# A change to a kernel

A Trainium2 kernel in raw Bass. Each change is traced through the code before it is run; then its result is given, and at the end why.

## The inputs

From the reference program:

~~~python
D_MODEL = 2048
BATCH = 1
SEQ = 256
DEPTH = 2
CHUNK = 64
Q_BLOCK = 128
ROPE_THETA = 10000.0
EPS = 1e-6
NEG_INF = -1e30
N_BRANCH = 4
BRANCH_WIDTH = 512
A_GROUPS = 4
A_GROUP_W = 128
A_WIDTH = A_GROUPS * A_GROUP_W
A_BLOCK = 128
B_HEADS = 4
B_Q_RANK = 512
B_KV_RANK = 256
B_NOPE = 128
B_ROPE = 64
B_V = 128
B_WIDTH = B_HEADS * B_V
C_HEADS = 4
C_HEAD_DIM = 128
C_WIDTH = C_HEADS * C_HEAD_DIM
C_IDX_HEADS = 8
C_IDX_DIM = 64
C_TOPK = 256
D_HEADS = 8
D_KV_HEADS = 2
D_HEAD_DIM = 64
D_WIDTH = D_HEADS * D_HEAD_DIM
D_WINDOW = 128
D_WINDOW_CHUNKS = D_WINDOW // CHUNK
IN_WIDTH = sum(w for _, w in IN_SPLITS)
kernel_name = "chunk_causal_hybrid_gated_parallel_mixers"
_drawn_inputs = setup_inputs
def setup_inputs(seed: int = 0) -> dict:
    key = jax.random.key(seed)
    ks = jax.random.split(key, 16)
    f32 = jnp.float32
    def nrm(k, shape, scale):
        return jax.random.normal(k, shape, f32) * scale
    return {
        "x": nrm(ks[0], (BATCH, SEQ, D_MODEL), 1.0),
        "pre_norm_g": 1.0 + nrm(ks[1], (DEPTH, D_MODEL), 0.02),
        "w_in": nrm(ks[2], (DEPTH, D_MODEL, IN_WIDTH), D_MODEL ** -0.5),
        "a_ln_g": 1.0 + nrm(ks[3], (DEPTH, A_WIDTH), 0.02),
        "a_w_s": nrm(ks[4], (DEPTH, A_GROUPS, A_BLOCK, A_BLOCK), A_BLOCK ** -0.5),
        "a_b_s": 1.0 + nrm(ks[5], (DEPTH, A_GROUPS, A_BLOCK), 0.02),
        "b_q_norm_g": 1.0 + nrm(ks[6], (DEPTH, B_Q_RANK), 0.02),
        "b_kv_norm_g": 1.0 + nrm(ks[7], (DEPTH, B_KV_RANK), 0.02),
        "b_w_uq": nrm(ks[8], (DEPTH, B_Q_RANK, B_HEADS, B_NOPE + B_ROPE), B_Q_RANK ** -0.5),
        "b_w_ukv": nrm(ks[9], (DEPTH, B_KV_RANK, B_HEADS, B_NOPE + B_V), B_KV_RANK ** -0.5),
        "c_ik_norm_g": 1.0 + nrm(ks[10], (DEPTH, C_IDX_DIM), 0.02),
        "d_sinks": nrm(ks[11], (DEPTH, D_HEADS), 0.5),
        "w_branch": nrm(ks[12], (DEPTH, N_BRANCH, BRANCH_WIDTH, D_MODEL), BRANCH_WIDTH ** -0.5),
        "w_out": nrm(ks[13], (DEPTH, D_MODEL, D_MODEL), D_MODEL ** -0.5),
        "post_norm_g": 1.0 + nrm(ks[14], (DEPTH, D_MODEL), 0.02),
    }
def setup_inputs(seed=0):
    import zlib
    import numpy as np
    out = dict(_drawn_inputs(seed))
    spreads = {}
    factors = {'a_ln_g': 3.243, 'a_b_s': 2.791, 'b_q_norm_g': 8.0, 'b_kv_norm_g': 6.114, 'd_sinks': 8.0}
    for name, (base, spread) in spreads.items():
        noise = np.random.default_rng([zlib.crc32(name.encode()), seed]).standard_normal(out[name].shape)
        drawn = base * np.exp(spread * noise) if base else spread * noise
        out[name] = __import__('jax').numpy.asarray(drawn.astype(out[name].dtype))
    for name, factor in factors.items():
        out[name] = (out[name] * factor).astype(out[name].dtype)
    return out
~~~

## The kernel

This version passes the check below. Parts that the changes do not touch are left out, as marked.

~~~python
from contextlib import ExitStack
import numpy as np
import concourse.bass as bass
from concourse import mybir
F32 = mybir.dt.float32
F32R = mybir.dt.float32r
BF16 = mybir.dt.bfloat16
I32 = mybir.dt.int32
ALU = mybir.AluOpType
ACT = mybir.ActivationFunctionType
AX_X = mybir.AxisListType.X
P = 128
# ... lines 13 to 16 left out
N_BRANCH, BW = 4, 512
BKT = BW // P
A_GROUPS = 4
B_HEADS, B_NOPE, B_ROPE, B_V = 4, 128, 64, 128
# ... lines 21 to 25 left out
N_SEL = SEQ // 4
D_HEADS, D_KV, D_DIM = 8, 2, 64
D_FIRST = SEQ - 3 * CHUNK
EPS = 1e-6
NEG = -1e30
TAKEN = -3e38
COL = {}
_at = 0
for _name, _w in (("a_u", 512), ("a_v", 512), ("a_z", 512), ("b_cq", 512), ("b_ckv", 256), ("b_kr", 64),
                  ("b_z", 512), ("c_q", 512), ("c_k", 128), ("c_v", 128), ("c_iq", 512), ("c_ik", 64),
                  ("c_iw", 8), ("c_z", 512), ("d_q", 512), ("d_k", 128), ("d_v", 128), ("d_z", 512)):
    COL[_name] = _at
    _at += _w
MIX = _at
KC = 2
NW = 512
MG = 12
MW = MIX // MG
SLOTS = 4
HALVED = 3
WARM = 10
COLUMNS = DEPTH * (KT + A_GROUPS)
CPG = KT // KC
NG = D_MODEL // NW
GATES = N_BRANCH * NG
LATENT_AT = 9
LATENT = 5
CPB = BKT // KC
CG = CPG + CPB
LATENT0 = LATENT_AT * CPG
GATE0 = MG * CPG + LATENT
OUT0 = GATE0 + GATES * CG
CHUNKS = OUT0 + NG * CPG
POOL_LO = [GATE0 + 2 * CG + 6, GATE0 + 2 * CG + 8, GATE0 + 3 * CG + 5]
assert MW * MG == MIX and MW % 2 == 0
LAT_GROUPS = 4
DR_GATE = MG + LAT_GROUPS
DR_OUT = DR_GATE + GATES
DRAINS = DR_OUT + NG
PAIRS = 2
OUT = ([(n, c) for n in range(3) for c in range(6)] + [(n, c) for n in range(3) for c in range(6, CPG)] +
       [(3, c) for c in range(CPG)])
# ... lines 68 to 74 stand in the diff
UNITS = [[g * CPG + i for g in pairs for i in PAIR_UNITS] for pairs in MIX_PAIRS]
def unit_number(l, j):
    return sum(len(units) for units in UNITS[:l]) + UNITS[l].index(j)
def unit_of(l, j):
    return j if j in UNITS[l] else j - 1 if j - 1 in UNITS[l] else None
GELU_C, GELU_S = 0.044715, float(np.sqrt(2.0 / np.pi))
PE_STEPS = (["A2", "B3k", "B3q", "B4", "B6",
             "C2", "C3", "C4", "C5", "D2", "C7", "D3", "D6a", "D6b", "out3"])
ACT_STEPS = (["ss", "gsq", "gelu", "e4", "zA", "B1", "zB", "yA", "B3k", "B3q", "B4", "zC", "zD",
              "C2", "C3", "C4", "yB", "C5", "D2", "yC", "D3", "zT0", "zT1", "yD",
              "M0", "M1", "M2", "M3"] + [f"sq{n}{t}" for n in range(3) for t in range(2)] + ["sq30", "rt0"])
ACT_LAST = ["sq31", "rt1"]
DVE_STEPS = (["rn", "garg", "A1", "Y4", "gelu", "vn", "zA", "Bn", "Bt", "A2", "yAt", "B1", "yA", "zB", "ikn", "B4max",
              "pbt", "iqt", "zC", "zD", "B6", "yBt", "cqt", "C3", "sel0", "C4", "sel1", "yB", "C5max", "dt", "pct", "D2max", "C7", "yCt",
              "zr0", "pt0", "yC", "D3max", "zr1", "pt1", "D6a", "D6b", "yD", "mt0", "mt1", "mt2", "M0", "M1", "mt3", "M2", "M3"] +
             [f"og{n}" for n in range(3)] + ["mp"])
POOL_STEPS = ["kr", "q", "c", "d"]
HEADS = [f"hT{b}" for b in range(8)]
PE_ALL = [PE_STEPS + ["hA"], HEADS[:4] + PE_STEPS]
ACT_ALL = [HEADS[1:] + ["ss", "e2"] + ACT_STEPS[1:] + ["hA0", "hA1"] + ACT_LAST, HEADS[:4] + ["ss"] + HEADS[4:] + ACT_STEPS[1:] + ACT_LAST]
DVE_ALL = [HEADS[1:] + ["rn", "Y2"] + DVE_STEPS[1:] + ["hA0", "hA1"],
           ["hT0", "hT1", "xn1", "hT2", "hT3", "xn2", "xb2", "xn3", "xb3", "rn"] + HEADS[4:] + DVE_STEPS[1:]]
POOL_ALL = [["mask"] + POOL_STEPS, POOL_STEPS]
class Steps:
    def __init__(self, sem, layers):
        self.sem, self.layers, self.n = sem, layers, 0
        self.names = [name for names in layers for name in names]
    def did(self, name):
        assert self.names[self.n] == name, (self.names[self.n], name)
        self.n += 1
        return self.sem, 1
    def at(self, layer, name):
        return sum(len(names) for names in self.layers[:layer]) + self.layers[layer].index(name) + 1
def trunk(nc, x, x_t, w_in, a_ln_g, a_w_t, b_q_norm_g, b_kv_norm_g, b_w_uq, b_w_ukv,
          c_ik_norm_g, d_sinks, w_branch, w_out, post_norm_g, tables, masks, out):
    with ExitStack() as ctx:
        def sb(name, shape, dt=F32):
            return ctx.enter_context(nc.sbuf_tensor(name, shape, dt))
        def over(name, at, shape, dt):
            return nc.alloc_sbuf_tensor_at(name, shape, dt, offset=at)
        def sem(name):
            return ctx.enter_context(nc.semaphore(name))
# ... lines 117 to 162 left out
        aw_loaded, gains_loaded, post_loaded = sem("aw_loaded"), sem("gains_loaded"), sem("post_loaded")
# ... lines 164 to 188 left out
        dve_s, pool_s = Steps(sem("dve_steps"), DVE_ALL), Steps(sem("pool_steps"), POOL_ALL)
# ... lines 190 to 195 left out
        g_ln, g_q, g_kv, g_ik, sink = (gains[:, 0:512], gains[:, 512:1024], gains[:, 1024:1280],
# ... lines 197 to 223 left out
        a_wT = rows(0, 2).rearrange("p k (h s) -> p (k h) s", h=2)
# ... lines 225 to 241 left out
        def wslot(buf, slot, shape):
            nk, n = shape
# ... lines 244 to 268 left out
        def load_residual(eng, src, n):
            c = slice(n * NW, (n + 1) * NW)
            eng.dma_start(area[:, :, c], src[0].rearrange("(t p) d -> p t d", p=P)[:, :, c]).then_inc(res_loaded[n], 16)
# ... lines 272 to 291 left out
        def _(sp):
            def move(dst, src, i, moved):
                a = i // 2
                p = slice(32 * a, 32 * (a + 1))
                blocks = src[p].rearrange("p i (kt b s) -> p i kt b s", b=4, s=32)
                for b in (2 * (i % 2), 2 * (i % 2) + 1):
                    to = dst[32 * b:32 * (b + 1)].rearrange("p i (kt a s) -> p i kt a s", a=4, s=32)
# ... lines 299 to 351 left out
            def load(l, j, src):
# ... lines 353 to 359 left out
                sp.dma_start(wslot(raw, slot, src.shape[1:]), src).then_inc(raw_loaded[slot], 16)
                moves(l, j)
            def of(w, l, k0, nk, c0, n):
                return w[bass.ds(l, 1), k0 * P:(k0 + nk) * P, bass.ds(c0, n)].rearrange("a (k p) n -> p (a k) n", p=P)
# ... lines 364 to 370 left out
            for l in range(DEPTH):
# ... lines 372 to 401 left out
                for src in (of(b_w_uq, l, 0, KC, 0, nope), of(b_w_uq, l, KC, KC, 0, nope), of(b_w_uq, l, 0, BKT, nope, rope),
                            of(b_w_ukv, l, 0, KC, 0, nope), of(b_w_ukv, l, 0, KC, nope, B_HEADS * B_V)):
                    load(l, j, src)
                    j += 1
                mix_groups(LATENT_AT, MG - LATENT_AT, LATENT0 + LATENT)
                for g2 in range(GATES // 2):
                    for h in range(2):
                        for c in range(CG):
                            j = GATE0 + h * CG + c + g2 * (2 * CG)
                            if c < CPG:
                                src = of(w_in, l, KC * c, KC, g2 * (2 * NW) + (MIX + h * NW), NW)
                            else:
                                k0 = KC * (c - CPG)
                                src = w_branch[bass.ds(l, 1), bass.ds(g2 // 2, 1), k0 * P:(k0 + KC) * P,
                                               bass.ds((g2 % 2) * (2 * NW) + h * NW, NW)].rearrange(
# ... lines 417 to 423 left out
                            load(l, j, src)
# ... lines 425 to 433 left out
        def _(pool):
            links = [0]
            def link(ins):
                links[0] += 1
                ins.then_inc(pool_link, 1)
                pool.wait_ge(pool_link, links[0])
            def rope(dst, src, cos, sin, t, heads, d, copies=1, step=None):
                def halves(ap):
                    return ap.rearrange("p (h e d) -> p h e d", h=heads, e=2)
                hd = d // 2
                a = tmp[:, 0, 0:heads * d].rearrange("p (h e d) -> p h e d", h=heads, e=2)
                b = tmp[:, 1, 0:heads * d].rearrange("p (h e d) -> p h e d", h=heads, e=2)
                c4 = cos[:, t].unsqueeze(1).unsqueeze(1).to_broadcast([P, heads, 2, hd])
                s3 = sin[:, t].unsqueeze(1).to_broadcast([P, heads, hd])
                pool.tensor_tensor(a, src, c4, ALU.mult)
                pool.tensor_tensor(b[:, :, 0], src[:, :, 1], s3, ALU.mult)
                link(pool.tensor_tensor(b[:, :, 1], src[:, :, 0], s3, ALU.mult))
                for i in range(copies):
                    pool.tensor_tensor(dst[i][:, :, 0], a[:, :, 0], b[:, :, 0], ALU.subtract)
                    last = pool.tensor_tensor(dst[i][:, :, 1], a[:, :, 1], b[:, :, 1], ALU.add)
                return last
            def split_heads(ap, heads):
                return ap.rearrange("p (h e d) -> p h e d", h=heads, e=2)
            pool.memset(tmp[:, 0, 8:16], 0.0).then_inc(act_drained, PAIRS)
            pool.memset(tmp[:, 0, 16:24], 0.0).then_inc(dve_drained, PAIRS)
            for l in range(DEPTH):
                def store(n):
                    c = slice(n * NW, (n + 1) * NW)
                    if n == 0:
                        pool.wait_ge(head_ready, l * 3)
                    else:
                        pool.wait_ge(dve_s.sem, dve_s.at(l, f"xn{n}"))
                    pool.sem_inc(pool_waited, 1)
                    pool.dma_start(out[0].rearrange("(t p) d -> p t d", p=P)[:, :, c], wide[:, :, c]).then_inc(x_stored, 16)
                if l == 0:
                    pool.wait_ge(mm_done, SLOTS + CPG)
                    pool.dma_start(mask_rows, masks).then_inc(masks_loaded, 16)
                    pool.dma_start(tabs[:], tables).then_inc(consts_loaded, 16)
                    pool.wait_ge(masks_loaded, 16)
                    pool.sem_inc(pool_waited, 1)
                    pool.tensor_copy(mask[:], mask_rows).then_inc(*pool_s.did("mask"))
                else:
                    for n in range(NG):
# ... lines 477 to 486 stand in the diff
                    if n > 0:
                        pool.wait_ge(left_lo, n)
                    h = left_sum.rearrange("p (k t) s -> p k t s", k=2)
                    link(pool.tensor_tensor(left_sum.rearrange("p f s -> p (f s)"), first.rearrange("p k s -> p (k s)").bitcast(F32),
                                            second.rearrange("p k s -> p (k s)").bitcast(F32), ALU.add))
                    pool.tensor_tensor(left_raw[:, 1], h[:, 0, 0], h[:, 0, 1], ALU.subtract)
                    link(pool.tensor_tensor(left_raw[:, 0], h[:, 0, 1], h[:, 1, 1], ALU.add))
                    link(pool.tensor_tensor(left_raw[:, 2], left_raw[:, 0], h[:, 0, 0], ALU.subtract))
                    link(pool.tensor_tensor(left_raw[:, 3], h[:, 1, 0], left_raw[:, 2], ALU.subtract))
# ... lines 496 to 504 stand in the diff
                    kr = split_heads(part("b_kr", B_ROPE, t), 1)
                    last = rope([split_heads(kr_twice[:, t, i * 64:(i + 1) * 64], 1) for i in range(2)],
                                kr, cos64, sin64, t, 1, B_ROPE, copies=2)
                    if t + 1 < TT:
                        link(last)
                last.then_inc(*pool_s.did("kr"))
                pool.wait_ge(pool_s.sem, pool_s.at(l, "kr"))
                pool.wait_ge(act_drained, l * DR_OUT + LATENT_AT + 2 + PAIRS)
                pool.wait_ge(dve_drained, l * DRAINS + LATENT_AT + 2 + PAIRS)
                for t in range(TT):
                    src = split_heads(lat_q[:, t], B_HEADS)
                    last = rope([split_heads(q_rope[:, t], B_HEADS)], src, cos64, sin64, t, B_HEADS, B_ROPE)
                    if t + 1 < TT:
                        link(last)
                last.then_inc(*pool_s.did("q"))
                pool.wait_ge(pool_s.sem, pool_s.at(l, "q"))
                pool.wait_ge(act_drained, l * DR_OUT + 14 + PAIRS)
                pool.wait_ge(dve_drained, l * DRAINS + 14 + PAIRS)
                pool.wait_ge(dve_s.sem, dve_s.at(l, "ikn"))
                for t in range(TT):
                    for name, heads, d, co, si in (("c_q", C_HEADS, C_DIM, cos128, sin128), ("c_k", 1, C_DIM, cos128, sin128),
                                                   ("c_iq", I_HEADS, I_DIM, cos64, sin64)):
                        v = split_heads(part(name, heads * d, t), heads)
                        link(rope([v], v, co, si, t, heads, d))
                    v = split_heads(part("c_ik", I_DIM, t), 1)
                    last = rope([split_heads(ik_twice[:, t, i * 64:(i + 1) * 64], 1) for i in range(2)],
                                v, cos64, sin64, t, 1, I_DIM, copies=2)
                    if t + 1 < TT:
                        link(last)
                last.then_inc(*pool_s.did("c"))
                pool.wait_ge(pool_s.sem, pool_s.at(l, "c"))
                pool.wait_ge(act_drained, l * DR_OUT + DR_GATE + PAIRS)
                pool.wait_ge(dve_drained, l * DRAINS + DR_GATE + PAIRS)
                for t in range(TT):
                    v = split_heads(part("d_q", D_HEADS * D_DIM, t), D_HEADS)
                    link(rope([v], v, cos64, sin64, t, D_HEADS, D_DIM))
                    v = split_heads(part("d_k", D_KV * D_DIM, t), D_KV)
                    twice = dk_twice[:, t].rearrange("p (h i e d) -> p i h e d", h=D_KV, i=2, e=2)
                    last = rope([twice[:, 0], twice[:, 1]], v, cos64, sin64, t, D_KV, D_DIM, copies=2)
                    if t + 1 < TT:
                        link(last)
# ... lines 546 to 555 left out
                pool.dma_start(post_g, post_norm_g[bass.ds(l, 1)].to_broadcast([P, D_MODEL])).then_inc(post_loaded, 16)
        @block.scalar
        def _(act):
            def split(l, j, jn=None):
                jn = j if jn is None else jn
                n, s = w_shape(jn), slot_of(l, jn)
                act.wait_ge(raw_loaded[s], (l * CHUNKS + j) // SLOTS * 16 + 16)
                act.wait_ge(mm_done, l * CHUNKS + j + 1)
                act.activation(wslot(w_hi, s, n), wslot(raw, s, n), ACT.Copy).then_inc(hi_done, 1)
            def form_split(l, j):
                u, n = unit_number(l, j), w_shape(j)[1]
                split(l, j)
# ... lines 568 to 576 left out
            def splits(l, a, b):
                for j in range(a, b):
                    if unit_of(l, j) is None:
                        split(l, j)
                    elif unit_of(l, j) == j:
                        form_split(l, j)
            def left_split(l, c):
                act.wait_ge(left_made, l * FORMED + c + 1)
                act.activation(left_forms[:, c, 0], left_raw, ACT.Copy).then_inc(left_hi, 1)
# ... lines 586 to 594 left out
            def drain(l, q, dst, seen, scale=1.0):
                act.wait_ge(mm_done, l * CHUNKS + seen + 1 + SLOTS)
                act.activation(dst, bank(group_bank(l, q), 0, dst.shape[-1]), ACT.Copy, scale=scale).then_inc(act_drained, 1)
            def moved_hi(l, name, moved, src, buf, scale):
                act.wait_ge(moved, l * 256 + 256)
                for i in range(2):
                    last = act.activation(yT[:, buf, 0, 2 * i:2 * i + 2].rearrange("p k s -> p (k s)"), src[:, i], ACT.Copy, scale=scale)
                last.then_inc(*act_s.did(name))
            def merged_hi(l, n, moved, src, seen):
                act.wait_ge(moved, l * 256 + 256)
                act.wait_ge(mm_done, l * CHUNKS + seen + 1 + SLOTS)
                for i in range(2):
                    k = 4 * n + 2 * i
                    last = act.activation(lhs[:, 0, k:k + 2].rearrange("p k s -> p (k s)"), src[:, i], ACT.Copy)
# ... lines 609 to 619 left out
            def gate_turned(t, b):
                dst = part("d_q", BW).rearrange("p i (k s) -> p i k s", k=2)[:, :, :, t * P:(t + 1) * P]
                act.activation(dst, bank(b).rearrange("p (i k s) -> p i k s", i=2, k=2), ACT.Copy).then_inc(*act_s.did(f"zT{t}"))
            def evac(dst, b, a=0, n=512):
                return act.activation(dst, bank(b, a, n), ACT.Copy)
# ... lines 625 to 628 left out
            for l in range(DEPTH):
# ... lines 630 to 642 left out
                def squares(part, c):
                    for t in range(TT):
                        last = act.activation(area[:, t, c], wide[:, t, c], ACT.Square, accum_out=ss[:, t, part:part + 1])
                    return last
                if l == 0:
                    n = w_shape(0)[1]
                    for k in range(KC):
                        act.wait_ge(first_loaded if k == 0 else raw_loaded[0], 16)
                        act.activation(wslot(w_hi, 0, (KC, n))[:, k], wslot(raw, 0, (KC, n))[:, k], ACT.Copy).then_inc(
                            first_hi if k == 0 else hi_done, 1)
                    act.wait_ge(first_x, 16)
                    for c in range(1, CPG):
                        act.wait_ge(xt_loaded[c], 16)
                        for k in range(KC * c, KC * (c + 1)):
                            last = act.activation(lhs[:, 0, k], xT[:, k], ACT.Copy, scale=gcol(l, k))
                        last.then_inc(*act_s.did(f"hT{c}"))
                        if c < HALVED:
                            act.wait_ge(raw_loaded[c], 16)
                            for k in range(KC):
                                act.activation(wslot(w_hi, c, (KC, n))[:, k], wslot(raw, c, (KC, n))[:, k], ACT.Copy).then_inc(
                                    first_hi if k == 0 else hi_done, 1)
                        else:
                            split(l, c)
                    act.activation(gcols[:], proj[:, 0, x_at:1024], ACT.Copy)
                else:
                    splits(l, 3, 4)
                    input_hi(0, P)
                    input_hi(1, P)
                    splits(l, 4, 6)
                    input_hi(2)
                    input_hi(3)
                    splits(l, 6, 9)
                    act.wait_ge(dve_s.sem, dve_s.at(l, "xn2"))
                    squares(0, slice(0, 3 * NW))
                    splits(l, 9, 11)
                    act.wait_ge(dve_s.sem, dve_s.at(l, "xn3"))
                    squares(1, slice(3 * NW, D_MODEL)).then_inc(*act_s.did("ss"))
                    splits(l, 11, 18)
                    moved_input_hi(0)
                    splits(l, 18, 25)
                    moved_input_hi(1)
# ... lines 684 to 694 stand in the diff
                        splits(l, j, j + 1)
                        for i in range(NG):
                            splits(l, j + 1 + i, j + 2 + i)
                            act.wait_ge(x_loaded[i], 16)
                            last = squares(i, slice(i * NW, (i + 1) * NW))
                        last.then_inc(*act_s.did("ss"))
                        splits(l, j + 5, j + 6)
                    else:
# ... lines 703 to 725 stand in the diff
                act.wait_ge(dve_drained, l * DRAINS + 3 + PAIRS)
                act.wait_ge(x_stored, l * (NG * 16))
                act.activation(gelu_arg, uv, ACT.Square).then_inc(*act_s.did("gsq"))
                j = 5 * CPG
                splits(l, j, j + 4)
                splits(l, j + 4, j + 5)
                act.wait_ge(dve_s.sem, dve_s.at(l, "garg"))
                act.activation(gelu_arg, gelu_arg, ACT.Tanh, scale=GELU_S * GELU_C).then_inc(*act_s.did("gelu"))
                splits(l, j + 5, j + 7)
                first_partial(l, 4)
                splits(l, j + 7, j + 8)
                half_tanh("zA", "a_z")
                for g in (6, 7, 8):
                    j = g * CPG
                    if g == 6:
                        splits(l, j, j + 2)
                        scaled(l, 4)
                        splits(l, j + 2, j + 4)
                        scaled(l, 5)
                    else:
                        splits(l, j, j + 4)
                        drain(l, g - 1, col(g - 1), j - 1, rn_of_tile)
                    splits(l, j + 4, j + 5)
                    splits(l, j + 5, j + 8)
                    if g == 8:
                        act.wait_ge(n_moved, l * 256 + 256)
                        for i, (buf, k) in enumerate(((0, 0), (0, 2), (1, 0))):
                            last = act.activation(yT[:, buf, 0, k:k + 2].rearrange("p k s -> p (k s)"), n_turned[:, i], ACT.Copy)
                        last.then_inc(*act_s.did("B1"))
                act.wait_ge(dve_s.sem, dve_s.at(l, "Bn"))
                half_tanh("zB", "b_z")
                j = LATENT0
                splits(l, j, j + 4)
                drain(l, 8, col(8), j - 1, rn_of_tile)
                splits(l, j + 4, j + 5)
                drain(l, 9, qnT[:, 0:2].rearrange("p k s -> p (k s)"), j + 1)
                splits(l, j + 5, j + 6)
                drain(l, 10, lat_q[:, 0], j + 2)
                splits(l, j + 6, j + 7)
                drain(l, 11, knT[:, 0:2].rearrange("p k s -> p (k s)"), j + 3)
                splits(l, j + 7, j + 8)
# ... lines 767 to 914 left out
        def _(dve):
# ... lines 916 to 922 left out
            def split(l, j, jn=None):
                jn = j if jn is None else jn
                if j in POOL_LO:
                    return
                n, s = w_shape(jn), slot_of(l, jn)
                dve.wait_ge(hi_done, l * CHUNKS + j + 1)
                dve.tensor_tensor(wslot(w_lo, s, n), wslot(raw, s, n), wslot(w_hi, s, n).bitcast(F32),
                                  ALU.subtract).then_inc(lo_done, 1)
            def form_split(l, j):
# ... lines 932 to 940 left out
                split(l, j)
# ... lines 942 to 956 left out
            def splits(l, a, b):
                for j in range(a, b):
                    if unit_of(l, j) is None:
                        split(l, j)
                    elif unit_of(l, j) == j:
                        form_split(l, j)
            def left_split(l, c):
                dve.wait_ge(left_hi, l * FORMED + c + 1)
                dve.tensor_tensor(left_forms[:, c, 1], left_raw, left_forms[:, c, 0].bitcast(F32), ALU.subtract).then_inc(left_lo, 1)
# ... lines 966 to 980 left out
            def drain(l, q, dst, seen, scale=1.0):
                dve.wait_ge(mm_done, l * CHUNKS + seen + 1 + SLOTS)
                dve.tensor_scalar(dst, bank(group_bank(l, q) + 1, 0, dst.shape[-1]), scale, None, ALU.mult).then_inc(dve_drained, 1)
# ... lines 984 to 999 left out
            def mean_square(dst, v, n):
                return dve.tensor_tensor_reduce(gate[:, 0, 0:n], v, v, 1.0 / n, EPS,
                                                ALU.mult, ALU.add, dst)
            def both(buf, i, k):
                return (buf[:, i, k:k + 2].rearrange("p k s -> p (k s)"))
            def y_turned(name, src, buf, scale):
                dve.wait_ge(act_s.sem, act_s.at(l, name))
                for i in range(2):
                    last = dve.scalar_tensor_tensor(out=both(yT[:, buf], 1, 2 * i), in0=src[:, i], scalar=scale,
                                                    in1=both(yT[:, buf], 0, 2 * i).bitcast(F32), op0=ALU.mult, op1=ALU.subtract)
                last.then_inc(*dve_s.did(name))
            def blocks_turned(dst, src):
                for t in range(TT):
                    to = dst.rearrange("p i (k t c) -> p t i k c", t=TT, c=P)[:, t]
                    last = dve.transpose(to, src[:, t].rearrange("p (i k c) -> p i k c", k=2, c=P))
                return last
            def merged_lo(l, n, src):
                dve.wait_ge(act_s.sem, act_s.at(l, f"M{n}"))
                for i in range(2):
                    k = 4 * n + 2 * i
                    last = dve.tensor_tensor(both(lhs, 1, k), src[:, i], both(lhs, 0, k).bitcast(F32), ALU.subtract)
                last.then_inc(*dve_s.did(f"M{n}"))
            def prob_blocks(dst):
                for i in range(dst.shape[1]):
                    last = dve.transpose(dst[:, i], prob[:, i * NW:(i + 1) * NW])
# ... lines 1025 to 1042 left out
            def attended(name, dst, z, b0, heads, ts):
                dve.wait_ge(pe_s.sem, pe_s.at(l, name))
                for i, t in enumerate(ts):
                    r = rinv[:, t, 0:heads].unsqueeze(2).to_broadcast([P, heads, BW // heads])
                    link(dve.tensor_tensor(dst[:, t].rearrange("p (h d) -> p h d", h=heads),
                                           bank(b0 + i).rearrange("p (h d) -> p h d", h=heads), r, ALU.mult))
                    last = dve.tensor_tensor(dst[:, t], dst[:, t], z[:, t], ALU.mult)
                last.then_inc(*dve_s.did(name))
            def gate_over_sum(name, t):
# ... lines 1052 to 1054 left out
                dve.tensor_tensor(z, z, rinv[:, t].unsqueeze(2).to_broadcast([P, D_HEADS, D_DIM]), ALU.mult).then_inc(*dve_s.did(name))
# ... lines 1056 to 1070 left out
            for l in range(DEPTH):
# ... lines 1072 to 1107 left out
                if l == 0:
# ... lines 1109 to 1113 left out
                                          ALU.subtract).then_inc(first_lo if k == 0 else lo_done, 1)
                    for k in range(KC):
                        dve.wait_ge(first_x if k == 0 else xt_loaded[0], 16)
                        dve.tensor_scalar(lhs[:, 0, k], xT[:, k], gcol(l, k), None, ALU.mult).then_inc(first_lhs, 1)
                        dve.wait_ge(first_lhs, 2 * k + 1)
                        xT_lo(k).then_inc(first_lhs, 1)
                        half_lo(0, k)
                    for c in range(1, CPG):
                        dve.wait_ge(act_s.sem, act_s.at(l, f"hT{c}"))
                        for k in range(KC * c, KC * (c + 1)):
                            last = xT_lo(k)
                        last.then_inc(*dve_s.did(f"hT{c}"))
                        if c < HALVED:
                            for k in range(KC):
                                half_lo(c, k)
                        else:
                            split(l, c)
                else:
                    splits(l, 3, 4)
                    input_lo(0, P)
                    input_lo(1, P)
                    last_group(0)
                    last_group(1).then_inc(dve_drained, 1)
                    stream(1)
                    splits(l, 4, 6)
                    input_lo(2)
                    input_lo(3)
                    splits(l, 6, 7)
                    stream(2)
                    input_blocks(2)
                    splits(l, 7, 8)
                    dve.wait_ge(dve_drained, l * DRAINS + PAIRS)
                    stream(3)
                    splits(l, 8, 9)
                    input_blocks(3)
                    splits(l, 9, 12)
                    norm()
                    splits(l, 12, 18)
                    moved_input_lo(0)
                    splits(l, 18, 25)
                    moved_input_lo(1)
                    splits(l, 25, 28)
# ... lines 1156 to 1166 stand in the diff
                    if l == 0 and g == 1:
                        splits(l, j + 4, j + 5)
                        norm()
# ... lines 1170 to 1192 stand in the diff
                    dve.wait_ge(act_s.sem, act_s.at(l, "gsq"))
                    last = dve.scalar_tensor_tensor(out=gelu_arg[:, t], in0=gelu_arg[:, t], scalar=1.0 / GELU_C, in1=uv[:, t],
                                                    op0=ALU.add, op1=ALU.mult)
                last.then_inc(*dve_s.did("garg"))
                splits(l, j + 2, j + 5)
                dve.memset(a_wT[64:128, :, 0:64], 0.0).then_inc(*dve_s.did("A1"))
                splits(l, j + 5, j + 8)
                partials(l, 4)
                j = 6 * CPG
                splits(l, j, j + 1)
                pair_drain(l, 4, 0)
                dve.wait_ge(act_s.sem, act_s.at(l, "gelu"))
                u, v = part("a_u", BW), part("a_v", BW)
                dve.scalar_tensor_tensor(out=u, in0=gelu_arg[:, :, 0:BW], scalar=1.0, in1=u, op0=ALU.add, op1=ALU.mult)
                link(dve.scalar_tensor_tensor(out=v, in0=gelu_arg[:, :, BW:2 * BW], scalar=1.0, in1=v, op0=ALU.add, op1=ALU.mult))
                for t in range(TT):
                    last = dve.bn_stats(bn[:, t], v[:, t])
                last.then_inc(*dve_s.did("gelu"))
                splits(l, j + 1, j + 2)
                pair_drain(l, 4, 1)
                splits(l, j + 2, j + 5)
                dve.wait_ge(dve_s.sem, dve_s.at(l, "gelu"))
                own_wait()
                for t in range(TT):
                    last = dve.bn_aggr(mv[:, t], bn[:, t])
                link(last)
                link(dve.tensor_scalar(ms[:, 0:2], mv[:, :, 1], 0.25, EPS, ALU.mult, ALU.add))
                link(rsqrt(2))
                link(dve.tensor_scalar(rs[:, 0:2], rs[:, 0:2], 0.5, None, ALU.mult))
                for t in range(TT):
                    last = dve.tensor_scalar(v[:, t], v[:, t], mv[:, t, 0:1], rs[:, t:t + 1], ALU.subtract, ALU.mult)
                link(last)
                dve.wait_ge(gains_loaded, l * 80 + 80)
                dve.tensor_tensor(v, v, g_ln.unsqueeze(1).to_broadcast([P, TT, BW]), ALU.mult).then_inc(*dve_s.did("vn"))
                splits(l, j + 5, j + 8)
                times_silu("zA", "a_z")
                j = 7 * CPG
                splits(l, j, j + 1)
                dve.wait_ge(dve_s.sem, dve_s.at(l, "zA"))
                cq, ckv = part("b_cq", BW), part("b_ckv", B_KV_RANK)
                dve.wait_ge(act_drained, l * DR_OUT + 5 + PAIRS)
# ... lines 1234 to 1237 left out
                for t in range(TT):
                    dve.scalar_tensor_tensor(out=cq[:, t], in0=cq[:, t], scalar=rs[:, t:t + 1], in1=g_q, op0=ALU.mult, op1=ALU.mult)
                    last = dve.scalar_tensor_tensor(out=ckv[:, t], in0=ckv[:, t], scalar=rs[:, 2 + t:3 + t], in1=g_kv, op0=ALU.mult, op1=ALU.mult)
# ... lines 1241 to 1249 left out
                bb = gcols[:, DEPTH * KT + l * A_GROUPS:DEPTH * KT + (l + 1) * A_GROUPS].unsqueeze(2).to_broadcast([P, A_GROUPS, P])
# ... lines 1251 to 1304 left out
                dve.tensor_tensor(ik, ik, g_ik.unsqueeze(1).to_broadcast([P, TT, I_DIM]), ALU.mult).then_inc(*dve_s.did("ikn"))
# ... lines 1306 to 1326 left out
                def sink_maxima(name, out_name, t):
# ... lines 1328 to 1334 left out
                    link(dve.scalar_tensor_tensor(out=mx[:, t], in0=mx[:, t], scalar=D_DIM ** -0.5, in1=sink, op0=ALU.mult, op1=ALU.max))
                    dve.tensor_tensor(ex[:, t], sink, mx[:, t], ALU.subtract)
# ... lines 1337 to 1349 left out
                def select(name, t, r0, r1):
                    width = 128 * (t + 1)
                    first, dst = idx_score[:, t, 0:width], idx_work[:, t, 0:width]
                    for r in range(r0, r1):
                        src = dst if r else first
                        own_wait()
                        link(dve.max(top[:], src))
                        own_wait()
                        link(dve.match_replace(dst, top[:], src, TAKEN))
                    if r1 == N_SEL // 8:
                        link(dve.tensor_scalar(dst, dst, TAKEN, None, ALU.not_equal))
                        dve.tensor_scalar(sel[:, t, 0:width], dst, NEG, None, ALU.mult).then_inc(*dve_s.did(name))
                def merge(G, ahead=lambda: None):
# ... lines 1363 to 1366 left out
                    for t in range(TT):
                        dst = cols[:, t] if b == 0 else gate[:, t]
                        last = dve.scalar_tensor_tensor(out=dst, in0=gate[:, t], scalar=1.0, in1=bank(2 + t), op0=ALU.add, op1=ALU.mult)
# ... lines 1370 to 1531 left out
        def _(pe):
            def chunk(l, j, jn, left, k0, nk, n, b0, first, last, begun=()):
# ... lines 1534 to 1536 left out
                for k in range(nk):
                    for t in range(TT):
                        hi, lo = (left[:, i, k0 + k, t * P:(t + 1) * P] for i in range(2))
# ... lines 1540 to 1543 left out
                for k in range(nk):
                    for t in range(TT):
                        mm = pe.matmul(bank(b0 + t, 0, n), left[:, 0, k0 + k, t * P:(t + 1) * P], wl[:, k],
                                       start=False, stop=last and k == nk - 1)
                mm.then_inc(mm_done, 1)
            def product(b, left, right, n, first, last):
                pe.matmul(bank(b, 0, n), left[0], right[0], start=first, stop=False)
                pe.matmul(bank(b, 0, n), left[1], right[0], start=False, stop=False)
                return pe.matmul(bank(b, 0, n), left[0], right[1], start=False, stop=last)
            def plain_products(l, j, c, first, last):
# ... lines 1554 to 1563 left out
                pe.wait_ge(left_lo, l * FORMED + c + 1)
# ... lines 1565 to 1584 left out
            def pair(l, a):
# ... lines 1586 to 1590 left out
                for o in PAIR_ORDER:
                    c = int(o[-1])
                    if o == "U0":
                        second_free(l, a)
                    if o[0] == "U":
                        plain_products(l, a * CPG + i, c, c == 0, c == FORMED - 1)
                        i += 2
                    elif o[0] == "T":
                        formed_products(l, a * CPG + PAIR_UNITS[c], c, c == 0, c == FORMED - 1)
# ... lines 1600 to 1604 left out
            def chunks(l, j0, left, n, b0, a, b, total=CPG):
                for c in range(a, b):
                    chunk(l, j0 + c, j0 + c, left, KC * c, KC, n, b0, c == 0, c == total - 1)
# ... lines 1608 to 1610 left out
            def turn(b, col, src):
                n = src.shape[-1]
                return pe.transpose(ps[0:n, b, col:col + P], src, ident)
            def turn_heads(b0, src, n):
                for k in range(n):
                    for t in range(TT):
                        last = turn(b0 + k // 2, (k % 2) * SEQ + t * P, src[:, t, k * P:(k + 1) * P])
# ... lines 1618 to 1620 left out
            def scores(t, heads, place, m, part, first=0):
                width = 128 * (t + 1)
                for b, hs in by_bank(place, heads, t):
                    if m is not None:
                        pe.matmul(bank(b, 0, len(hs) * width), identb, m.unsqueeze(1).to_broadcast([P, len(hs), width]),
# ... lines 1626 to 1667 left out
            for l in range(DEPTH):
# ... lines 1669 to 1691 left out
                if l > 0:
# ... lines 1693 to 1704 left out
                    for j in range(4, 4 * CPG):
# ... lines 1706 to 1708 left out
                        if j == 6:
                            seen(dve_s, "hT3")
# ... lines 1711 to 1741 left out
                for g in range(6, 9):
                    j = g * CPG
                    b0 = 2 * (g % 2)
                    if g == 7:
                        pe.wait_ge(aw_loaded, l * 32 + 32)
                        seen(dve_s, "A1")
                        seen(dve_s, "vn")
                        for t in range(TT):
                            for i in range(A_GROUPS):
                                mm = pe.matmul(bank(4 + t, i * P, P), a_wT[:, i], part("a_v", BW, t)[:, i * P:(i + 1) * P],
# ... lines 1752 to 1757 left out
                def turned_chunk(j, left, k0, nk, b0, first, last):
                    lo_seen(pe, l, j)
                    wh, wl = (wslot(w, slot_of(l, j), (nk, B_HEADS * B_NOPE)) for w in (w_hi, w_lo))
                    for k in range(nk):
                        hi, lo = (left[:, i, k0 + k] for i in range(2))
# ... lines 1763 to 1919 left out
    for dim, at in ((64, 128), (128, 256)):
# ... lines 1921 to 1930 left out
_INS = ["x", "x_t", "w_in", "a_ln_g", "a_w_t", "b_q_norm_g", "b_kv_norm_g", "b_w_uq", "b_w_ukv",
        "c_ik_norm_g", "d_sinks", "w_branch", "w_out", "post_norm_g"]
def laid_out(inputs):
# ... lines 1934 to 1936 left out
    a["a_w_t"] = a["a_w_s"].transpose(0, 3, 1, 2)
    for name in ("b_w_uq", "b_w_ukv"):
        w = a[name].reshape(DEPTH, -1, B_HEADS, a[name].shape[-1])
        a[name] = np.concatenate([w[..., 0:B_NOPE].reshape(*w.shape[:2], -1), w[..., B_NOPE:].reshape(*w.shape[:2], -1)], axis=-1)
    return a
def kernel(**inputs):
# ... lines 1943 to 1948 left out
    for name, a in [(n, np.ascontiguousarray(laid[n])) for n in _INS] + [("tables", tab), ("masks", masks)]:
        arrays[f"in_{name}_dram"] = a
        args.append(nc.dram_tensor(f"in_{name}_dram", a.shape, mybir.dt.from_np(a.dtype), kind="ExternalInput").ap())
# ... lines 1952 to 1955 left out
~~~

## The check

Each version is built for the chip and then run in the instruction-level simulator with its race detector on. The run must end, and the outputs must be finite and agree with the reference within bounds. A version can fail by a data race, a semaphore race, a deadlock, NaN or inf, wrong values, a read of memory that it has not written, or a refusal by the build. The simulator fills memory that was never written with NaN and refuses most reads of bytes that still belong to an earlier tile. The race detector takes semaphore waits and drains, with what follows from them, as order. Queue order serves between TensorE's matmuls and transposes, except in the row-tile case below; on another engine it does not order a compute instruction's write after an earlier compute instruction's read, whatever the distance. It also counts as data races, when nothing orders them, two engines on one PSUM bank and 32-partition quadrant, reads included; two matmuls from different row tiles of one tiling mode into one bank and quadrant; and two Pool instructions in which different Q7 cores both read or both write the same 16 partitions, the cores being counted from each operand's start partition. A wait on an engine's compute instruction covers its earlier compute instructions. Most reads of SBUF or PSUM bytes last written under another tensor's name are refused, padding included.

## Change 1, to the kernel above

~~~diff
--- before.py
+++ after.py
@@ -68,7 +68,7 @@
 OUT_END = [max(i for i, (m, _) in enumerate(OUT) if m == n) for n in range(NG)]
 SEAM = [(g, 2 * u + c) for u in range(4) for g in range(4) for c in range(2)]
 FORMED = 2
-PAIR_ORDER = "D02 D03 U0 D12 T0 D13 D04 U1 D14 T1 D05 D15 D06 D07 D16 D17".split()
+PAIR_ORDER = "D02 D03 U0 D04 D12 T0 D13 U1 D05 D14 T1 D15 D06 D07 D16 D17".split()
 PAIR = [hc for o in PAIR_ORDER for hc in {"D": [(int(o[1]), int(o[-1]))], "U": [(0, int(o[1])), (1, int(o[1]))], "T": []}[o[0]]]
 PAIR_UNITS = [PAIR.index((0, c)) for c in range(FORMED)]
 MIX_PAIRS = [(2, 4), (4,)]
@@ -477,10 +477,6 @@
                         store(n)
                     pool.wait_ge(act_s.sem, act_s.at(l, "ss"))
                     pool.wait_ge(x_stored, l * (NG * 16))
-                pool.dma_start(a_wT[0:64], a_w_t[l, 0:64]).then_inc(aw_loaded, 16)
-                pool.dma_start(a_wT[64:128, :, 64:128], a_w_t[l, 64:128, :, 64:128]).then_inc(aw_loaded, 16)
-                for dst, src in ((g_ln, a_ln_g), (g_q, b_q_norm_g), (g_kv, b_kv_norm_g), (g_ik, c_ik_norm_g), (sink, d_sinks)):
-                    pool.dma_start(dst, src[bass.ds(l, 1)].to_broadcast([P, src.shape[1]])).then_inc(gains_loaded, 16)
                 def left(c):
                     n = l * FORMED + c
                     first, second = lhs[:, 0, KC * c:KC * c + 2], lhs[:, 1, KC * c:KC * c + 2]
@@ -496,9 +492,17 @@
                     pool.sem_inc(left_made, 1)
                 if l == 0:
                     pool.wait_ge(first_lhs, 2 * KC)
-                pool.wait_ge(dve_s.sem, dve_s.at(l, "hT3" if l == 0 else "hT7"))
-                for c in range(FORMED):
-                    left(c)
+                    pool.wait_ge(dve_s.sem, dve_s.at(l, "hT3"))
+                    for c in range(FORMED):
+                        left(c)
+                pool.dma_start(a_wT[0:64], a_w_t[l, 0:64]).then_inc(aw_loaded, 16)
+                pool.dma_start(a_wT[64:128, :, 64:128], a_w_t[l, 64:128, :, 64:128]).then_inc(aw_loaded, 16)
+                for dst, src in ((g_ln, a_ln_g), (g_q, b_q_norm_g), (g_kv, b_kv_norm_g), (g_ik, c_ik_norm_g), (sink, d_sinks)):
+                    pool.dma_start(dst, src[bass.ds(l, 1)].to_broadcast([P, src.shape[1]])).then_inc(gains_loaded, 16)
+                if l > 0:
+                    pool.wait_ge(dve_s.sem, dve_s.at(l, "hT7"))
+                    for c in range(FORMED):
+                        left(c)
                 pool.wait_ge(dve_s.sem, dve_s.at(l, "A2"))
                 pool.wait_ge(consts_loaded, 16)
                 for t in range(TT):
@@ -684,11 +688,11 @@
                     splits(l, 25, 28)
                     act.wait_ge(dve_s.sem, dve_s.at(l, "rn"))
                     for g in range(4):
-                        splits(l, 28 + 2 * g, 30 + 2 * g)
+                        splits(l, 28 + 2 * g if g < 2 else 30 + g, 30 + 2 * g if g < 2 else 31 + g)
                         if g < FORMED:
                             left_split(l, g)
                         drain(l, g, proj[:, 0, g * MW:(g + 1) * MW], group_end(l, g), rn[:, 0:1])
-                    splits(l, 36, 40)
+                    splits(l, 34, 40)
                 for g in range(1, 2 if l == 0 else 1):
                     j = g * CPG
                     if l == 0 and g == 1:
@@ -703,23 +707,23 @@
                         splits(l, j, j + 4)
                     act.wait_ge(dve_s.sem, dve_s.at(l, "rn"))
                     drain(l, g - 1, proj[:, 0, (g - 1) * MW:g * MW], group_end(l, g - 1), rn[:, 0:1])
-                    for i in (6, 7):
-                        splits(l, j + i, j + i + 1)
-                        left_split(l, i - 6)
+                    splits(l, j + 6, j + 8)
+                    left_split(l, 0)
                 if l == 0:
                     j = 2 * CPG
                     splits(l, j, j + 1)
                     drain(l, 1, proj[:, 0, MW:2 * MW], j - 1, rn[:, 0:1])
                     splits(l, j + 1, j + 4)
-                    for c in range(2, FORMED):
+                    for c in range(1, FORMED):
                         left_split(l, c)
                     splits(l, j + 4, j + 15)
                     first_partial(l, 2)
                     splits(l, j + 15, j + 17)
+                    splits(l, j + 17, j + 18)
                     scaled(l, 2)
-                    splits(l, j + 17, j + 19)
+                    splits(l, j + 18, j + 21)
                     scaled(l, 3)
-                    splits(l, j + 19, j + 24)
+                    splits(l, j + 21, j + 24)
                 rn_of_tile = rn[:, 0:1]
                 def col(g):
                     return proj[:, 0, g * MW:(g + 1) * MW]
@@ -1156,11 +1160,11 @@
                     dve.wait_ge(dve_s.sem, dve_s.at(l, "rn"))
                     dve.wait_ge(x_stored, l * (NG * 16))
                     for g in range(4):
-                        splits(l, 28 + 2 * g, 30 + 2 * g)
+                        splits(l, 28 + 2 * g if g < 2 else 30 + g, 30 + 2 * g if g < 2 else 31 + g)
                         if g < FORMED:
                             left_split(l, g)
                         drain(l, g, proj[:, 1, g * MW:(g + 1) * MW], group_end(l, g), rn[:, 1:2])
-                    splits(l, 36, 40)
+                    splits(l, 34, 40)
                 for g in range(1, 2 if l == 0 else 1):
                     j = g * CPG
                     splits(l, j, j + 4)
@@ -1170,23 +1174,22 @@
                         splits(l, j + 5, j + 6)
                     dve.wait_ge(dve_s.sem, dve_s.at(l, "rn"))
                     drain(l, g - 1, proj[:, 1, (g - 1) * MW:g * MW], group_end(l, g - 1), rn[:, 1:2])
-                    for i in (6, 7):
-                        splits(l, j + i, j + i + 1)
-                        left_split(l, i - 6)
+                    splits(l, j + 6, j + 8)
+                    left_split(l, 0)
                 if l == 0:
                     j = 2 * CPG
                     splits(l, j, j + 1)
                     drain(l, 1, proj[:, 1, MW:2 * MW], j - 1, rn[:, 1:2])
                     splits(l, j + 1, j + 4)
-                    for c in range(2, FORMED):
+                    for c in range(1, FORMED):
                         left_split(l, c)
                     splits(l, j + 4, j + 16)
                     partials(l, 2)
                     splits(l, j + 16, j + 17)
                     pair_drain(l, 2, 0)
-                    splits(l, j + 17, j + 19)
+                    splits(l, j + 17, j + 18)
                     pair_drain(l, 2, 1)
-                    splits(l, j + 19, j + 24)
+                    splits(l, j + 18, j + 24)
                 j = 5 * CPG
                 for t in range(TT):
                     splits(l, j + t, j + t + 1)
~~~

### Trace

1. Hunks in order.
 - `PAIR_ORDER`: D04 moves to before D12, and D05 to before D14. This touches `PAIR`, `PAIR_UNITS`, the load order and PE's pair loop.
 - Pool, first hunk: the seven DMAs (`a_wT`, gains) leave their old place. They use `aw_loaded` and `gains_loaded`.
 - Pool, second hunk: for l == 0 `left(0)` and `left(1)` now precede those DMAs; for l > 0 the DMAs still precede the lefts.
 - ACT layer 1: split ranges around the first four drains become 28-29, 30-31, 32, 33, then 34-39.
 - ACT layer 0: `left_split(l, 1)` moves past `drain(l, 1)`; `scaled(2)` and `scaled(3)` move by a split or two.
 - DVE layer 1: the same ranges as ACT.
 - DVE layer 0: the same `left_split` move; `pair_drain(l, 2, 1)` moves one split earlier.

2. Indices of the new order. `PAIR` becomes (0,2)0, (0,3)1, (0,0)2, (1,0)3, (0,4)4, (1,2)5, (1,3)6, (0,1)7, (1,1)8, (0,5)9, (1,4)10, (1,5)11, (0,6)12, (0,7)13, (1,6)14, (1,7)15. That is 16 entries, each pair (half, chunk) once. `PAIR_UNITS` is [2, 7], as with the old order. `UNITS` stays [18, 23, 34, 39] and [34, 39], so `unit_number` is unchanged.

3. Do start and stop still fall on the right chunks? Within half 0 the D order is 2,3,4,5,6,7, and within half 1 it is 2,3,4,5,6,7, so the first and last D of each half are the same. U0, T0, U1, T1 also keep their order, and PE reads `c == 0` and `c == FORMED - 1` from the names. The first D12 now comes at index 5 rather than 4, still after U0's `second_free(l, a)`.

4. T0 runs after chunk index 5 (was 4), T1 after index 10 (was 9). Could a form buffer be overwritten before a later T has read it? In layer 0 `form_split(l, 23)` on ACT comes after `act.wait_ge(mm_done, l * CHUNKS + j + 1)`; with the count starting at SLOTS, 24 means chunk 19 done, so this wait alone does not cover T0 after chunk 21. The rest of `form_split` and the end of `formed_products` are left out; whatever guards the form buffers sits there. With the old order T0 came after chunk 20, so the printed wait did not cover it there either: another guard, or a separate buffer for each of the two, must exist. If there is a guard and it waits on T0 itself, T0 needs chunks through 21, whose splits precede 23 on both engines, so no cycle forms. For unit 34, T1 of pair 2 needs chunk 26 only.

5. Split coverage, layer 0, ACT: 16; 17-19 (18 forms 18 and 19); 20-30 (23 forms 23 and 24); 31, 32; 33; 34-36 (34 forms both); 37-39 (39 forms 39 and 40). The following `splits(l, j, j + 4)` at j = 40 skips 40, because `unit_of` gives 39. DVE: 16; 17-19; 20-31; 32; 33; 34-39. No chunk is missed or repeated.

6. Layer 1: g = 0 gives range 28..30, g = 1 gives 30..32, g = 2 gives 32..33, g = 3 gives 33..34, then 34..40. Contiguous on both engines. In `SEAM` the last chunks of groups 0 to 3 are 25, 27, 29 and 31. `drain(l, 3)` after split 33 waits for chunk 31, whose hi and lo came earlier on both engines. It therefore asks for nothing from work behind it.

7. Left forms, layer 0. Pool `left(0)` follows hT3; `left_made` reaches 1. ACT does splits 14 and 15, then `left_split(0)`; DVE waits `left_hi` 1 and raises `left_lo` to 1. Pool's `left(1)` has `pool.wait_ge(left_lo, n)` with n = 1, so `left_raw` is not rewritten before DVE, and through `left_hi` ACT, has read it. `left_made` becomes 2. `range(1, FORMED)` then runs c = 1 on ACT and DVE after split 19.

8. Can that late split block PE? U0 is at chunk 18 and needs `left_lo` 1, given after split 15. U1 is at chunk 23 and needs 2. ACT's `left_split(1)` waits only on Pool, which waits only on `left_lo` 1. `drain(l, 1)` just before waits on chunk 15, long split. Split 19 waits on chunk 15. No cycle.

9. Pool's moved DMAs. Layer 0 now issues them after `left(1)`. The waits ahead of them are all the old ones plus hT3 and `left_lo` 1, so earlier readers of those bytes stay ordered at least as well. First consumers: `dve.wait_ge(gains_loaded, l * 80 + 80)` before `g_ln`, five DMAs of 16; `pe.wait_ge(aw_loaded, l * 32 + 32)` before the `a_wT` matmul at g = 7. These are far behind U1, and `left(1)` depends on neither. The memset named A1 writes `a_wT[64:128, :, 0:64]`, disjoint from both DMA targets. The aliases behind `rows(0, 2)` and `left_sum` are left out.

10. Does any engine need those DMAs before `left(1)`? The printed waits on their semaphores are only those at vn and g = 7. `pool.sem_inc(pool_waited, 1)` for the masks stays ahead of the lefts.

11. Pair drains, layer 0. ACT `scaled(2)` follows split 33, which waits for chunk 29. DVE `pair_drain(2, 0)` follows split 32, `pair_drain(2, 1)` follows split 33. `scaled(3)` follows splits 34-36; split 36 needs chunk 32 done. Chunk 32 is D02 of pair 4, first half; its lo precedes `pair_drain(2, 1)`, and `second_free` comes only at U0, chunk 34. If chunk 32 waits for group 2's drains, `scaled(2)` and `pair_drain(2, 0)` are already ahead of split 36. Is there a cycle if `second_free` waits on `scaled(3)`? That blocks chunk 34; split 36 needs only 32, so no.

12. Whether `scaled` waits on `pair_drain` or the reverse is in left-out lines. The printed pair 4 sequence has pair drains after DVE splits 48 and 49, and `scaled(4)`, `scaled(5)` after ACT splits 49 and 51. The new pair 2 pattern has 32 and 33, then 33 and 36: nearly the same spacing, ACT later by one. With `scaled` after `pair_drain` it closes at once.

13. `first_partial(l, 2)` after split 30 and `partials` after 31 need T1, behind chunk 26. For pair 4, the positions after 46 and 47 face T1 behind chunk 42. Both leave room for a T1 one chunk later. On PSUM, the Trainium skill says any two engines on one bank and quadrant collide, so these drains need waits; they are inside helpers that the diff leaves alone.

14. Weighing. No printed line gives a missed split, a short count or a cycle. The riskiest access is Pool's second `left_raw` write, closed by `pool.wait_ge(left_lo, n)`; the remaining doubt is a hard-coded position inside the unseen pair helpers that the shift of T0 and T1 could break. A pass is the forecast.

Verdict before the run: it passes the check (chance of passing: 80 in 100).

### Result

The version passed the check.

## Why change 1 passed

A near version deadlocked:

~~~text
DeadlockException: Deadlock detected!
simulate(): machine quiescent with 50 timeline(s) still parked — deadlock:
  core 0 I-134: parked on SemWait { wait: SyncWait { sync_type: semaphore, id: 111, ant_name: Some("lo_done"), wait_mode: sem_ge_imm, wait_value: Some(29), wait_reg: None }, receive_overhead_ns: 0 }
  core 0 I-2127: parked on SemWait { wait: SyncWait { sync_type: semaphore, id: 172, ant_name: Some("dve_steps"), wait_mode: sem_ge_imm, wait_value: Some(18), wait_reg: None }, receive_overhead_ns: 8 }
[cut]
~~~

From that version to this one:

~~~diff
--- before.py
+++ after.py
@@ -1182,5 +1182,5 @@
                     drain(l, 1, proj[:, 1, MW:2 * MW], j - 1, rn[:, 1:2])
                     splits(l, j + 1, j + 4)
-                    for c in range(2, FORMED):
+                    for c in range(1, FORMED):
                         left_split(l, c)
                     splits(l, j + 4, j + 16)
~~~

The easiest break is the second left form of layer 0. The change takes its split out of the g = 1 block, which now ends with `left_split(l, 0)`, so the later `for c in range(1, FORMED):` must make it on both ACT and DVE. With FORMED = 2 that loop runs once. ACT waits for `left_made` 2; DVE waits for `left_hi` 2 and raises `left_lo` to 2. PE's U1 needs that value: `pe.wait_ge(left_lo, l * FORMED + c + 1)` with c = 1. Pool's `pool.wait_ge(left_lo, n)` needs only 1 before it reuses `left_raw`, so no cycle forms.

In the near version DVE kept `range(2, FORMED)`, which is empty. `left_lo` stayed at 1, so likely PE stopped in U1, at its second chunk, 24, and splits and loads behind it starved. The printed part of the message names neither `left_lo` nor an engine. `dve_steps` 18 is layer 0's "A2", which Pool waits for, so I-2127 is likely Pool, a late victim. The `lo_done` 29 wait is likely another; its line is not among those printed. The rule comes from the code: a semaphore wait needs every increment it counts.

The trace in hindsight. The forecast was right. Steps 7 and 8 decided it: `range(1, FORMED)` runs c = 1 on ACT and DVE, and U1 needs `left_lo` 2. Step 9's list of added waits is incomplete: in layer 0 `pool.wait_ge(first_lhs, 2 * KC)` now also precedes the DMAs, which only adds order. Steps 4, 12 and 13 rested on left-out helpers (`form_split`, `scaled`, `partials`, `formed_products`), and step 9 left the aliases behind `rows(0, 2)` open. The result settles those doubts for this simulator run only; the chip was not run.

To carry over. When a per-item split moves from one loop to another on two cooperating engines, run both loop ranges on both engines and check that the last semaphore value still reaches what the consumer waits for.
